# Differential attention with relative position bias, then a gated convolution block

A Trainium2 kernel in raw Bass, and a series of changes to it. Each change is traced through the code, then its result is given.

The kernel streams weight chunks by DMA into a ring of four `w_raw` slots; ACT makes the high part of each, DVE or Pool the low part, and PE multiplies high and low parts into `acc`. Attention runs over four head pairs of 16 slots each: ACT empties `acc` into row buffers, PE transposes and forms scores in `bank_d`, DVE and ACT do the softmax, and DVE writes the gated head outputs into `m_rows`. PE then transposes `m_rows` in `m_fills` for the output projection, and the convolution block follows with its taps on DVE and its own projections. Counting semaphores order all engines; some start with counts granted by Pool memsets, so that the first users of a buffer do not block.

## The inputs

The reference program's inputs, by name, type and shape:

~~~text
x: float32 [1, 256, 2048]
norm_gain: float32 [2, 2048]
final_gain: float32 [2048]
rel_bias: float32 [32, 8]
attn_w_in: float32 [1, 2048, 8192]
attn_w_out: float32 [1, 2048, 2048]
attn_lq1: float32 [1, 128]
attn_lk1: float32 [1, 128]
attn_lq2: float32 [1, 128]
attn_lk2: float32 [1, 128]
attn_head_gain: float32 [1, 8, 256]
conv_w_in: float32 [1, 2048, 6144]
conv_b_in: float32 [1, 6144]
conv_dw: float32 [1, 31, 2048]
conv_dw_b: float32 [1, 2048]
conv_ln_g: float32 [1, 2048]
conv_ln_b: float32 [1, 2048]
conv_w_out: float32 [1, 2048, 2048]
conv_b_out: float32 [1, 2048]
~~~

## The kernel

This version passes the check below. Parts that the changes do not touch are left out, as marked.

~~~python
import math
from contextlib import ExitStack
import numpy as np
import concourse.bass as bass
from concourse import mybir
from concourse.alu_op_type import AluOpType as ALU
F32 = mybir.dt.float32
F32R = mybir.dt.float32r
ACT = mybir.ActivationFunctionType
AX = mybir.AxisListType
P = 128
SEQ = 256
D = 2048
HEADS = 8
HD = 128
VD = 2 * HD
TAPS = 31
BUCKETS = 32
MAX_DIST = 128
EPS = 1e-6
LN_EPS = 1e-5
LAMBDA_INIT = 0.8 - 0.6 * math.exp(-0.3 * 0)
ST = SEQ // P
KT = D // P
GW = 512
CK = 4
NCH = KT // CK
RING = 4
PAIRS = D // GW
REL = 2 * SEQ
BW = SEQ + P
PADW = SEQ + TAPS - 1
HALO = TAPS // 2
CHUNKS_ATT = 4 * NCH * PAIRS
CHUNKS_OUT = CHUNKS_ATT + NCH * PAIRS
CHUNKS_CONV = CHUNKS_OUT + 3 * NCH * PAIRS
CHUNKS = CHUNKS_CONV + NCH * PAIRS
POOL_FROM = CHUNKS_OUT + RING
def bucket_onehot():
    rel = np.arange(-(SEQ - 1), SEQ)
    n = np.abs(rel)
    nb = BUCKETS // 2
    exact = nb // 2
    far = exact + (np.log(np.maximum(n, 1).astype(np.float32) / np.float32(exact))
                   / np.float32(math.log(MAX_DIST / exact)) * np.float32(nb - exact)).astype(np.int32)
    bucket = np.where(rel > 0, nb, 0) + np.where(n < exact, n, np.minimum(far, nb - 1))
    hot = np.zeros((BUCKETS, REL), np.float32)
    hot[bucket, np.arange(rel.size)] = 1.0
    return hot
def build(nc, x, norm_gain, final_gain, rel_bias, attn_w_in, attn_w_out, attn_lq1, attn_lk1, attn_lq2,
          attn_lk2, attn_head_gain, conv_w_in, conv_b_in, conv_dw, conv_dw_b, conv_ln_g, conv_ln_b,
          conv_w_out, conv_b_out, onehot, out):
    with ExitStack() as ctx:
        def sb(name, shape, dt=F32, scope=ctx):
            return scope.enter_context(nc.sbuf_tensor("sb_" + name, shape, dt))
        def psum(name, shape):
            return ctx.enter_context(nc.psum_tensor("ps_" + name, shape, F32))
        def sem(name):
            return ctx.enter_context(nc.semaphore(name))
# ... lines 60 to 68 left out
        small = sb("small", [P, 64])
        grants = sb("grants", [P, 8])
        G_IN, G_CONV, G_HEAD, DW_B, LN_G, LN_B = range(6)
        lam_in = small[:, 0:4]
# ... lines 73 to 113 left out
        with ExitStack() as one:
            uT = sb("uT", [P, KT, PADW], F32, one)
            a_rows = sb("a_rows", [P, ST, GW], F32, one)
            s_rows = sb("s_rows", [P, ST, GW], F32, one)
            z_rows = sb("z_rows", [P, ST, GW], F32, one)
        with ExitStack() as one:
            b_out_bc = sb("b_out_bc", [P, D], F32, one)
            gain_bc = sb("gain_bc", [P, D], F32, one)
            y_rows = sb("y_rows", [P, ST, GW], F32, one)
            junk = sb("junk", [P, ST, GW], F32, one)
        acc = psum("acc", [P, 4, GW])
        bank_a = [psum(f"a{i}", [P, GW]) for i in range(2)]
        bank_d = [psum(f"d{i}", [P, GW]) for i in range(2)]
        line_dram = nc.dram_tensor("line_scratch", (HEADS, REL), F32, kind="Internal").ap()
        windows_dram = nc.dram_tensor("window_scratch", (HEADS, P, BW), F32, kind="Internal").ap()
        landed = [sem(f"chunk_landed{i}") for i in range(RING)]
        hi_ready = sem("hi_ready")
        lo_ready = sem("lo_ready")
        lo_ready_pool = sem("lo_ready_pool")
        w_free = sem("w_free")
        acc_free = sem("acc_free")
        a_full, a_free = sem("a_full"), sem("a_free")
        d_full, d_free = sem("d_full"), sem("d_free")
        split_hi = sem("split_hi")
        consts_ready = sem("consts_ready")
        params_landed, lam_landed, dw_clear = sem("params_landed"), sem("lam_landed"), sem("dw_clear")
        table_landed = sem("table_landed")
        x_landed = [sem(f"x_landed{i}") for i in range(PAIRS)]
        lam_prod_ready, lam_exp_ready = sem("lam_prod_ready"), sem("lam_exp_ready")
        line_stored = sem("line_stored")
        windows_stored = sem("windows_stored")
        bias_landed = sem("bias_landed")
        ss_ready, ms_ready, sd_ready, rstd_ready = (sem("ss_ready"), sem("ms_ready"), sem("sd_ready"),
                                                    sem("rstd_ready"))
        max_ready, exp_done, a_ready = sem("max_ready"), sem("exp_done"), sem("a_ready")
        o_ss_ready, o_ms_ready, o_sd_ready = sem("o_ss_ready"), sem("o_ms_ready"), sem("o_sd_ready")
        m_ready = sem("m_ready")
        dve_done = sem("dve_done")
        conv_bias_landed = [sem(f"conv_bias_landed{i}") for i in range(2)]
        halo_clear = sem("halo_clear")
        h_ready = sem("h_ready")
        gate_ready = sem("gate_ready")
        u_ready = sem("u_ready")
        tap_done = sem("tap_done")
        v_ready = sem("v_ready")
        mean_ready, centered, squared = sem("mean_ready"), sem("centered"), sem("squared")
        sq_used, ln_var, ln_sd, ln_inv_ready = (sem("sq_used"), sem("ln_var"), sem("ln_sd"), sem("ln_inv_ready"))
        normed, silued, gated, s_hi, s_lo = (sem("normed"), sem("silued"), sem("gated"), sem("s_hi"),
                                             sem("s_lo"))
        final_landed = sem("final_landed")
        y_ready_pre, gained = sem("y_ready_pre"), sem("gained")
        y_ready, out_ready, out_ready_act, out_stored = (sem("y_ready"), sem("out_ready"),
                                                         sem("out_ready_act"), sem("out_stored"))
        w_in = attn_w_in[0].rearrange("(kt p) n -> p kt n", p=P)
        w_out = attn_w_out[0].rearrange("(kt p) n -> p kt n", p=P)
        cw_in = conv_w_in[0].rearrange("(kt p) n -> p kt n", p=P)
        cw_out = conv_w_out[0].rearrange("(kt p) n -> p kt n", p=P)
        x_rows = x[0].rearrange("(st p) n -> p st n", p=P)
        out_rows = out[0].rearrange("(st p) n -> p st n", p=P)
        CONV_GROUPS = [(kind, n) for n in range(PAIRS) for kind in "ag"] + [("z", n) for n in range(PAIRS)]
        CONV_COL = {"a": 0, "g": D, "z": 2 * D}
        N_CONV = len(CONV_GROUPS)
        A_START, A_PER_PAIR = 4, 8
        A_CONV = A_START + A_PER_PAIR * PAIRS
        SPLITS = KT // 2
        D_SCORES = SPLITS
        D_M = D_SCORES + 4 * PAIRS
        D_X1 = D_M + SPLITS
        CONV_START, CONV_RATE = 10, 7
        STEPS = [(pair, tap) for pair in range(KT // 2) for tap in range(TAPS)]
        steps_at, done_at = {}, {}
        at = 0
        for i in range(NCH * N_CONV):
            if i >= CONV_START:
                steps_at[i] = STEPS[at:at + CONV_RATE]
                at += CONV_RATE
        assert at >= len(STEPS)
        for i, steps in steps_at.items():
# ... lines 192 to 199 left out
        FILLS = [fill for i in sorted(fills_at) for fill in fills_at[i]]
        def low_part_ready(eng, c):
            if c < POOL_FROM:
                eng.wait_ge(lo_ready, c + 1)
            else:
                eng.wait_ge(lo_ready_pool, c - POOL_FROM + 1)
        def empty_conv_fill(act, kind, n, f, empty_a):
            at_fill = A_CONV + FILLS.index((kind, n, f))
            k = 4 * n + 2 * f
            act.wait_ge(a_full, at_fill + 1)
            if kind == "u":
                act.wait_ge(halo_clear, 2)
                dst = uT[:, k:k + 2, HALO:HALO + SEQ]
            else:
                dst = zT[:, k:k + 2]
            act.activation(dst, bank_a[0][:].rearrange("p (k s) -> p k s", s=SEQ), ACT.Copy
                           ).then_inc(a_free, 1)
# ... lines 217 to 233 left out
        def _(sp):
            def load(c, slot, src):
                sp.dma_start(w_raw[slot][:], src).then_inc(landed[slot], 16)
            for q in range(PAIRS):
                sp.dma_start(xs[:, :, q * GW:(q + 1) * GW], x_rows[:, :, q * GW:(q + 1) * GW]).then_inc(
                    x_landed[q], 16)
                load(q, q, w_in[:, q * CK:(q + 1) * CK, 0:GW])
            def load_pair(j, first):
                for t in range(4):
                    for i in range(NCH):
                        if first and t == 0:
                            continue
                        sp.wait_ge(lo_ready, 16 * j + 4 * t + i - RING + 1)
                        load(0, i, w_in[:, i * CK:(i + 1) * CK, bass.ds(t * D + j * GW, GW)])
                    if t == 0:
                        if first:
                            sp.wait_ge(windows_stored, 16)
                        else:
                            sp.wait_ge(max_ready, 4 * j)
                        sp.dma_start(bias_w[:], windows_dram[bass.ds(j * 2, 2)].rearrange("h p i -> p h i")).then_inc(bias_landed, 16)
            sp.wait_ge(line_stored, 16)
            sp.dma_start(windows_dram, bass.AP(line_dram.tensor, line_dram.offset + P - 1,
                                               [[REL, HEADS], [-1, P], [1, BW]])).then_inc(windows_stored, 16)
            load_pair(0, True)
            with sp.Fori(1, PAIRS) as j:
                load_pair(j, False)
            c = CHUNKS_ATT
            for n in range(PAIRS):
                for i in range(NCH):
                    low_part_ready(sp, c - RING)
                    load(c, i, w_out[:, i * CK:(i + 1) * CK, n * GW:(n + 1) * GW])
                    c += 1
            for g, (kind, n) in enumerate(CONV_GROUPS):
                col = CONV_COL[kind] + n * GW
                for i in range(NCH):
                    low_part_ready(sp, c - RING)
                    load(c, i, cw_in[:, i * CK:(i + 1) * CK, col:col + GW])
                    c += 1
                    if i == 0:
                        if g >= 2:
                            sp.wait_ge(h_ready, 2 * (g - 1))
                        sp.dma_start(bias_bc[g % 2][:], bass.AP(conv_b_in.tensor, conv_b_in.offset + col,
                                                                [[0, P], [1, GW]])
                                     ).then_inc(conv_bias_landed[g % 2], 16)
            for n in range(PAIRS):
                for i in range(NCH):
                    low_part_ready(sp, c - RING)
                    load(c, i, cw_out[:, i * CK:(i + 1) * CK, n * GW:(n + 1) * GW])
                    c += 1
                if n == 0:
                    sp.wait_ge(s_lo, PAIRS)
                    sp.dma_start(b_out_bc[:], bass.AP(conv_b_out.tensor, conv_b_out.offset, [[0, P], [1, D]])
                                 ).then_inc(final_landed, 16)
                    sp.dma_start(gain_bc[:], bass.AP(final_gain.tensor, final_gain.offset, [[0, P], [1, D]])
                                 ).then_inc(final_landed, 16)
            for n in range(PAIRS):
                sp.wait_ge(out_ready, n + 1)
                sp.wait_ge(out_ready_act, n + 1)
                sp.dma_start(out_rows[:, :, n * GW:(n + 1) * GW], xs[:, :, n * GW:(n + 1) * GW]
                             ).then_inc(out_stored, 16)
            sp.wait_ge(out_stored, 16 * PAIRS)
        @block.gpsimd
        def _(pool):
            pool.memset(grants[:, 0:1], 0.0).then_inc(w_free, RING)
            pool.memset(grants[:, 1:2], 0.0).then_inc(acc_free, 4)
            pool.memset(grants[:, 2:3], 0.0).then_inc(a_free, 2)
            pool.memset(grants[:, 3:4], 0.0).then_inc(d_free, 2)
            pool.memset(grants[:, 4:5], 0.0).then_inc(m_ready, 4)
            pool.memset(dw_rows[:], 0.0).then_inc(dw_clear, 1)
            pool.memset(ident[:], 0.0).then_inc(consts_ready, 1)
            pool.memset(ones[:], 1.0).then_inc(consts_ready, 1)
            pool.memset(mean_w[:], 1.0 / D).then_inc(consts_ready, 1)
            pool.wait_ge(consts_ready, 3)
            pool.affine_select(out=ident[:], in_=ident[:], compare_op=ALU.not_equal, fill=1.0, base=0,
                               pattern=[[-1, P]], channel_multiplier=1).then_inc(consts_ready, 1)
            def low_part(c):
                pool.wait_ge(hi_ready, c + 1)
                pool.tensor_tensor(w_lo[c % RING][:], w_raw[c % RING][:], w_hi[c % RING][:].bitcast(F32),
                                   ALU.subtract).then_inc(lo_ready_pool, 1)
            pool.wait_ge(w_free, RING + CHUNKS_OUT)
            pool.memset(uT[:, :, 0:HALO], 0.0).then_inc(halo_clear, 1)
            pool.memset(uT[:, :, HALO + SEQ:PADW], 0.0).then_inc(halo_clear, 1)
            for i in range(NCH * N_CONV):
                c = CHUNKS_OUT + i + RING
                if c < CHUNKS:
                    low_part(c)
                kind, n = CONV_GROUPS[i // NCH]
                if i % NCH == NCH - 1 and kind == "g":
                    pool.wait_ge(gate_ready, 2 * (n + 1))
                    for st in range(ST):
                        pool.tensor_tensor(a_rows[:, st], a_rows[:, st], s_rows[:, st], ALU.mult
                                           ).then_inc(u_ready, 1)
            for c in range(CHUNKS_CONV + RING, CHUNKS):
                low_part(c)
        @block.scalar
        def _(act):
            def high_part(c, slot, turn):
                act.wait_ge(landed[slot], 16 * (turn + 1))
                act.wait_ge(w_free, c + 1)
                act.activation(w_hi[slot][:], w_raw[slot][:], ACT.Copy).then_inc(hi_ready, 1)
            def split_fill(n, f, hi, gain):
                act.wait_ge(d_full, n + 1)
                for e in range(2):
                    kt = 2 * f + e
                    act.activation(hi[:, kt], bank_d[n % 2][:, e * SEQ:(e + 1) * SEQ], ACT.Copy,
                                   scale=vecs[:, gain, kt:kt + 1]).then_inc(split_hi, 1)
            def empty_a(n, par, dst, full=None):
                act.wait_ge(a_full, n + 1)
                act.activation(dst, bank_a[par][:], ACT.Copy).then_inc(a_free, 1)
            for at_row, src in ((0, norm_gain.rearrange("l (k p) -> (l k) p", p=P)),
                                (32, attn_head_gain[0].rearrange("h (k p) -> (h k) p", p=P)),
                                (48, conv_dw_b[0].rearrange("(k p) -> k p", p=P)),
                                (64, conv_ln_g[0].rearrange("(k p) -> k p", p=P)),
                                (80, conv_ln_b[0].rearrange("(k p) -> k p", p=P))):
                act.dma_start(vec_rows[at_row:at_row + src.shape[0], :], src).then_inc(params_landed, 16)
            act.wait_ge(dw_clear, 1)
            act.dma_start(dw_rows[0:TAPS, :], conv_dw[0]).then_inc(params_landed, 16)
            act.dma_start(table[:], rel_bias).then_inc(table_landed, 16)
            act.dma_start(hot[:], onehot).then_inc(table_landed, 16)
            for i, v in enumerate((attn_lq1, attn_lk1, attn_lq2, attn_lk2)):
                act.dma_start(lam_in[:, i:i + 1], v.rearrange("a d -> d a")).then_inc(lam_landed, 16)
            act.wait_ge(a_full, 1)
            act.activation(vecs[:].rearrange("p a k -> p (a k)"), bank_a[0][:, 0:96], ACT.Copy
                           ).then_inc(a_free, 1)
            act.wait_ge(a_full, 2)
            act.activation(dwT[:].rearrange("p k t -> p (k t)"), bank_a[1][:], ACT.Copy).then_inc(a_free, 1)
            act.wait_ge(a_full, 3)
            act.activation(lam_exp, bank_a[0][:, 0:2], ACT.Exp).then_inc(a_free, 1)
            act.wait_ge(a_full, 4)
            act.activation(line[:], bank_a[1][0:HEADS, :], ACT.Copy).then_inc(a_free, 1)
            act.wait_ge(a_free, 2 + 4)
            act.dma_start(line_dram, line[:]).then_inc(line_stored, 16)
            act.activation(vecs[:, G_HEAD, :], vecs[:, G_HEAD, :], ACT.Copy, scale=1.0 - LAMBDA_INIT
                           ).then_inc(lam_exp_ready, 1)
            for q in range(PAIRS):
                for f in (2 * q, 2 * q + 1):
                    split_fill(f, f, act_hi, G_IN)
                high_part(q, q, 0)
            for q in range(PAIRS):
                act.wait_ge(x_landed[q], 16)
            act.wait_ge(line_stored, 16)
            for st in range(ST):
                act.activation(m_rows[:, st], xs[:, st], ACT.Square, accum_out=ss[:, st:st + 1]
                               ).then_inc(ss_ready, 1)
            act.wait_ge(ms_ready, 1)
            act.activation(sd, ms, ACT.Sqrt).then_inc(sd_ready, 1)
            def empty_acc(G, par, dst, func, scale):
                act.wait_ge(w_free, RING + NCH * (G + 1))
                for st in range(ST):
                    act.activation(dst[:, st], acc[:, 2 * par + st], func, scale=scale[:, st:st + 1]
                                   ).then_inc(acc_free, 1)
            def pair_slot(j, i):
                high_part(16 * j + i + RING, i % NCH, 4 * j + i // NCH + 1)
                G, A = 4 * j, A_START + A_PER_PAIR * j
                if i == 3:
                    act.wait_ge(rstd_ready, 2)
                    empty_acc(G, 0, qk_rows, ACT.Copy, rstd_q)
                if i == 5:
                    for f in range(2):
                        empty_a(A + f, f, qT[:, 2 * f:2 * f + 2].rearrange("p a s -> p (a s)"))
                if i == 7:
                    empty_acc(G + 1, 1, qk_rows, ACT.Copy, rstd)
                if i == 9:
                    for f in range(2):
                        empty_a(A + 2 + f, f, kT[:, 2 * f:2 * f + 2].rearrange("p a s -> p (a s)"))
                if i == 11:
                    empty_acc(G + 2, 0, v_rows, ACT.Copy, rstd)
                    for hq in range(4):
                        act.wait_ge(max_ready, 4 * j + hq + 1)
                        for c in range(2):
                            act.activation(probs[:, hq, c], probs[:, hq, c], ACT.Exp,
                                           bias=neg_max[:, 2 * hq + c:2 * hq + c + 1],
                                           accum_out=row_sum[:, 2 * hq + c:2 * hq + c + 1]
                                           ).then_inc(exp_done, 1)
                if i == 13:
                    for h in range(2):
                        empty_a(A + 4 + h, h, aT[:, h].rearrange("p k s -> p (k s)"))
                if i == 14:
                    act.wait_ge(m_ready, 4 * (j + 1))
                    for st in range(ST):
                        empty_a(A + 6 + st, st, o_rows[:, st])
                    act.wait_ge(a_free, 2 + A + 8)
                    for st in range(ST):
                        for h in range(2):
                            act.activation(probs[:, 2 * h + st, 1], o_rows[:, st, h * VD:(h + 1) * VD],
                                           ACT.Square, accum_out=o_ss[:, 2 * st + h:2 * st + h + 1]
                                           ).then_inc(o_ss_ready, 1)
                    act.wait_ge(o_ms_ready, j + 1)
                    act.activation(o_sd, o_ms, ACT.Sqrt).then_inc(o_sd_ready, 1)
                if i == 15:
                    empty_acc(G + 3, 1, g_rows, ACT.Silu, rstd)
            with act.Fori(0, PAIRS) as j:
                for i in range(16):
                    pair_slot(j, i)
            def hi_of(c):
                if c < CHUNKS:
                    high_part(c, c % RING, c // RING)
            def m_fills(i):
                if i < NCH:
                    for f in (2 * i, 2 * i + 1):
                        split_fill(D_M + f, f, act_hi, G_HEAD)
            def x1_fills(n):
                for f in (2 * n, 2 * n + 1):
                    split_fill(D_X1 + f, f, conv_hi, G_CONV)
            m_fills(0)
            for i in range(NCH * PAIRS):
                m_fills(i + 1)
                hi_of(CHUNKS_ATT + i + RING)
                if i % NCH == NCH - 1:
                    n = i // NCH
                    act.wait_ge(acc_free, 4 + 2 * (16 + n + 1))
                    for st in range(ST):
                        act.activation(zT[:, 8 * st + 2 * n:8 * st + 2 * n + 2].rearrange("p k s -> p (k s)"),
                                       xs[:, st, n * GW:(n + 1) * GW], ACT.Square,
                                       accum_out=ss[:, 4 * st + n:4 * st + n + 1]).then_inc(ss_ready, 1)
                if i % NCH == 1 and i > NCH:
                    x1_fills(i // NCH - 1)
# ... lines 451 to 476 left out
            def block_of(t, b):
                return t[:, 4 * b:4 * b + 4, 0:SEQ]
# ... lines 479 to 514 left out
        def _(dve):
            DVE_START, DVE_PER_PAIR = 3, 19
            chain = {"n": 0, "base": 0}
            def link(ins):
                chain["n"] += 1
                ins.then_inc(dve_done, 1)
                dve.wait_ge(dve_done, chain["base"] + chain["n"])
            def low_part(c, slot):
                dve.wait_ge(hi_ready, c + 1)
                dve.tensor_tensor(w_lo[slot][:], w_raw[slot][:], w_hi[slot][:].bitcast(F32), ALU.subtract
                                  ).then_inc(lo_ready, 1)
# ... lines 526 to 538 left out
            def norm_factor(turn, width):
                if width > 1:
                    link(dve.tensor_reduce(ms, ss.rearrange("p (s n) -> p s n", n=width), AX.X, ALU.add))
                    src = ms
                else:
                    src = ss[:, 0:2]
                dve.tensor_scalar(ms, src, 1.0 / D, EPS, ALU.mult, ALU.add).then_inc(ms_ready, 1)
                dve.wait_ge(sd_ready, turn)
                dve.reciprocal(rstd, sd).then_inc(rstd_ready, 1)
# ... lines 548 to 560 left out
            def pair_slot(j, i):
                low_part(16 * j + i + RING, i % NCH)
                if i == 10:
                    dve.wait_ge(bias_landed, 16 * (j + 1))
                    dve.wait_ge(a_full, A_START + A_PER_PAIR * j)
                    for hq in range(4):
                        h, qt = hq // 2, hq % 2
                        n = D_SCORES + 4 * j + hq
                        dve.wait_ge(d_full, n + 1)
                        off = (ST - 1 - qt) * P
                        window = bias_w[:, h, off:off + SEQ].unsqueeze(1).to_broadcast([P, 2, SEQ])
                        dve.tensor_tensor(probs[:, hq], bank_d[hq % 2][:].rearrange("p (c s) -> p c s", c=2),
                                          window, ALU.add).then_inc(d_free, 1)
                        dve.wait_ge(d_free, 2 + n + 1)
                        link(dve.tensor_reduce(row_max[:, 2 * hq:2 * hq + 2], probs[:, hq], AX.X, ALU.max))
                        dve.tensor_scalar(neg_max[:, 2 * hq:2 * hq + 2], row_max[:, 2 * hq:2 * hq + 2], -1.0,
                                          None, ALU.mult).then_inc(max_ready, 1)
                if i == 12:
                    dve.wait_ge(exp_done, 8 * (j + 1))
                    link(dve.reciprocal(row_inv, row_sum))
                    link(dve.tensor_scalar(row_inv[:, 1:8:2], row_inv[:, 1:8:2], neg_lam, None, ALU.mult))
                    for hq in range(4):
                        link(dve.tensor_scalar(probs[:, hq, 0], probs[:, hq, 0],
                                               row_inv[:, 2 * hq:2 * hq + 1], None, ALU.mult))
                        dve.scalar_tensor_tensor(probs[:, hq, 0], probs[:, hq, 1],
                                                 row_inv[:, 2 * hq + 1:2 * hq + 2], probs[:, hq, 0],
                                                 ALU.mult, ALU.add).then_inc(a_ready, 1)
                if i == 14:
                    dve.wait_ge(o_ss_ready, 4 * (j + 1))
                    dve.tensor_scalar(o_ms, o_ss, 1.0 / VD, EPS, ALU.mult, ALU.add).then_inc(o_ms_ready, 1)
                if i == 15:
                    dve.wait_ge(o_sd_ready, j + 1)
                    link(dve.reciprocal(o_rstd, o_sd))
                    dve.wait_ge(acc_free, 4 + 2 * (4 * j + 4))
                    for st in range(ST):
                        for h in range(2):
                            dve.scalar_tensor_tensor(
                                m_rows[:, st, bass.ds(j * GW + h * VD, VD)], o_rows[:, st, h * VD:(h + 1) * VD],
                                o_rstd[:, 2 * st + h:2 * st + h + 1], g_rows[:, st, h * VD:(h + 1) * VD],
                                ALU.mult, ALU.mult).then_inc(m_ready, 1)
            DVE_START = chain["n"]
            DVE_PER_PAIR = 4 + 2 + 4 + 1
# ... lines 603 to 608 left out
            def m_fills(i):
                if i < NCH:
                    for f in (2 * i, 2 * i + 1):
                        split_fill(D_M + f, KT, f, act_hi, act_lo, G_HEAD)
            def x1_fills(n):
                for f in (2 * n, 2 * n + 1):
                    split_fill(D_X1 + f, 2 * KT, f, conv_hi, conv_lo, G_CONV)
# ... lines 616 to 621 left out
                if i % NCH == NCH - 1:
                    n = i // NCH
                    dve.wait_ge(w_free, RING + CHUNKS_ATT + i + 1)
                    for st in range(ST):
                        cols = xs[:, st, n * GW:(n + 1) * GW]
                        dve.tensor_tensor(cols, acc[:, 2 * (n % 2) + st], cols, ALU.add).then_inc(acc_free, 1)
                if i % NCH == 1 and i > NCH:
                    x1_fills(i // NCH - 1)
            dve.wait_ge(ss_ready, ST + 2 * PAIRS)
            norm_factor(2, PAIRS)
            def step(pair, tap):
                s = pair * TAPS + tap
                for e in range(2):
                    k = 2 * pair + e
                    out_ = bank_d[e][:, 0:SEQ]
                    src = uT[:, k, tap:tap + SEQ]
                    if tap == 0:
                        if pair:
                            dve.wait_ge(v_ready, 2 * (pair - 1) + e + 1)
                        if e == 0:
                            fill = FILLS.index(("u", pair // 2, pair % 2))
                            dve.wait_ge(a_free, 2 + A_CONV + fill + 1)
                        dve.tensor_scalar(out_, src, dwT[:, k, 0:1], vecs[:, DW_B, k:k + 1], ALU.mult, ALU.add
                                          ).then_inc(tap_done, 1)
                    else:
                        dve.wait_ge(tap_done, 2 * s + e - 1)
                        dve.scalar_tensor_tensor(out_, src, dwT[:, k, tap:tap + 1], out_, ALU.mult, ALU.add
                                                 ).then_inc(tap_done, 1)
            for i in range(NCH * N_CONV):
                if i == 0:
                    x1_fills(PAIRS - 1)
                if i % NCH == NCH - 1:
                    g = i // NCH
                    kind, n = CONV_GROUPS[g]
                    rows = {"a": a_rows, "g": s_rows, "z": z_rows}[kind]
                    dve.wait_ge(w_free, RING + CHUNKS_OUT + i + 1)
                    if g == 0:
                        dve.wait_ge(rstd_ready, 3)
                    dve.wait_ge(conv_bias_landed[g % 2], 16 * (g // 2 + 1))
                    if kind in "ag" and n:
                        dve.wait_ge(a_full, A_CONV + FILLS.index(("u", n - 1, 1)) + 1)
                    if kind == "z" and n:
                        dve.wait_ge(a_full, A_CONV + FILLS.index(("z", n - 1, 1)) + 1)
                    for st in range(ST):
                        dve.scalar_tensor_tensor(rows[:, st], acc[:, 2 * (g % 2) + st], rstd[:, st:st + 1],
                                                 bias_bc[g % 2][:], ALU.mult, ALU.add).then_inc(h_ready, 1)
                for pair, tap in steps_at.get(i, ()):
                    step(pair, tap)
            def block_of(t, b):
                return t[:, 4 * b:4 * b + 4, 0:SEQ]
            def over_tiles(t):
                return t.unsqueeze(1).to_broadcast([P, 4, SEQ])
            dve.wait_ge(mean_ready, 1)
            for b in range(PAIRS):
                dve.tensor_tensor(block_of(uT, b), block_of(uT, b), over_tiles(bank_a[1][:, 0:SEQ]),
                                  ALU.subtract).then_inc(centered, 1)
            dve.wait_ge(sq_used, PAIRS)
            dve.tensor_scalar(ln_tmp[:], bank_a[0][:, 0:SEQ], LN_EPS, None, ALU.add).then_inc(ln_var, 1)
            dve.wait_ge(ln_sd, 1)
            dve.reciprocal(ln_inv[:], ln_tmp[:]).then_inc(ln_inv_ready, 1)
            dve.wait_ge(ln_inv_ready, 1)
            dve.wait_ge(a_free, 2 + A_CONV + len(FILLS))
            for b in range(PAIRS + 2):
                if b < PAIRS:
                    dve.tensor_tensor(block_of(uT, b), block_of(uT, b), over_tiles(ln_inv[:]), ALU.mult
                                      ).then_inc(normed, 1)
                if 1 <= b <= PAIRS:
                    dve.wait_ge(silued, 4 * b)
                    dve.tensor_tensor(block_of(uT, b - 1), block_of(uT, b - 1), block_of(zT, b - 1), ALU.mult
                                      ).then_inc(gated, 1)
                if b >= 2:
                    dve.wait_ge(s_hi, b - 1)
                    dve.tensor_tensor(block_of(conv_lo, b - 2), block_of(uT, b - 2),
                                      block_of(conv_hi, b - 2).bitcast(F32), ALU.subtract).then_inc(s_lo, 1)
            dve.wait_ge(final_landed, 32)
            for n in range(PAIRS):
                for st in range(ST):
# ... lines 699 to 718 left out
        def _(pe):
            def turn(dst, src, rows=P):
                return pe.transpose(dst, src, ident[0:rows, 0:rows])
            def free_a(n):
                pe.wait_ge(a_free, n + 1)
            def free_d(n):
                pe.wait_ge(d_free, n + 1)
# ... lines 726 to 739 left out
            def fill_features(n, rows, f):
                free_d(n)
                for e in range(2):
                    for st in range(ST):
                        kt = 2 * f + e
                        ins = turn(bank_d[n % 2][:, e * SEQ + st * P:e * SEQ + (st + 1) * P],
                                   rows[:, st, kt * P:(kt + 1) * P])
                ins.then_inc(d_full, 1)
# ... lines 748 to 751 left out
            def project(i, par, hi, lo):
                for k in range(CK):
                    kt = i * CK + k
                    for st in range(ST):
                        into = acc[:, 2 * par + st]
                        left_hi, left_lo = hi[:, kt, st * P:(st + 1) * P], lo[:, kt, st * P:(st + 1) * P]
                        pe.matmul(into, left_hi, w_hi[i][:, k], start=(kt == 0), stop=False)
                        pe.matmul(into, left_hi, w_lo[i][:, k], start=False, stop=False)
                        ins = pe.matmul(into, left_lo, w_hi[i][:, k], start=False, stop=(kt == KT - 1))
                ins.then_inc(w_free, 1)
            def pair_slot(j, i):
                t, A = i // NCH, A_START + A_PER_PAIR * j
                pe.wait_ge(lo_ready, 16 * j + i + 1)
                if i % NCH == 0:
                    pe.wait_ge(acc_free, 2 * (4 * j + t + 1))
                project(i % NCH, t % 2, act_hi, act_lo)
                if i in (5, 9):
                    pe.wait_ge(acc_free, 4 + 2 * (4 * j + (i - 1) // 4))
                    for f in range(2):
                        n = A + (0 if i == 5 else 2) + f
                        free_a(n)
                        for c in range(2):
                            for st in range(ST):
                                ins = turn(bank_a[f][:, c * SEQ + st * P:c * SEQ + (st + 1) * P],
                                           qk_rows[:, st, (2 * f + c) * HD:(2 * f + c + 1) * HD])
                        ins.then_inc(a_full, 1)
                if i == 10:
                    pe.wait_ge(a_free, 2 + A + 4)
                    for hq in range(4):
                        h, qt = hq // 2, hq % 2
                        free_d(D_SCORES + 4 * j + hq)
                        for c in range(2):
                            ins = pe.matmul(bank_d[hq % 2][:, c * SEQ:(c + 1) * SEQ],
                                            qT[:, 2 * h + c, qt * P:(qt + 1) * P], kT[:, 2 * h + c],
                                            start=True, stop=True)
                        ins.then_inc(d_full, 1)
                if i == 13:
                    pe.wait_ge(a_ready, 4 * (j + 1))
                    for h in range(2):
                        free_a(A + 4 + h)
                        for kt in range(ST):
                            for qt in range(ST):
                                ins = turn(bank_a[h][:, kt * SEQ + qt * P:kt * SEQ + (qt + 1) * P],
                                           probs[:, 2 * h + qt, 0, kt * P:(kt + 1) * P])
                        ins.then_inc(a_full, 1)
                if i == 14:
                    pe.wait_ge(acc_free, 4 + 2 * (4 * j + 3))
                    pe.wait_ge(a_free, 2 + A + 6)
                    for qt in range(ST):
                        free_a(A + 6 + qt)
                        for h in range(2):
                            for kt in range(ST):
                                ins = pe.matmul(bank_a[qt][:, h * VD:(h + 1) * VD],
                                                aT[:, h, kt, qt * P:(qt + 1) * P],
                                                v_rows[:, kt, h * VD:(h + 1) * VD],
                                                start=(kt == 0), stop=(kt == ST - 1))
                        ins.then_inc(a_full, 1)
            with pe.Fori(0, PAIRS) as j:
                for i in range(16):
                    pair_slot(j, i)
            def m_fills(i):
                if i < NCH:
                    pe.wait_ge(m_ready, 4 + 4 * (i + 1))
                    for f in (2 * i, 2 * i + 1):
                        fill_features(D_M + f, m_rows, f)
            def x1_fills(n):
                pe.wait_ge(acc_free, 4 + 2 * (16 + n + 1))
                for f in (2 * n, 2 * n + 1):
                    fill_features(D_X1 + f, xs, f)
            m_fills(0)
            for i in range(NCH * PAIRS):
                c, n = CHUNKS_ATT + i, i // NCH
                m_fills(i + 1)
                if i < NCH:
                    pe.wait_ge(d_free, 2 + D_M + 2 * (i + 1))
                pe.wait_ge(lo_ready, c + 1)
                if i % NCH == 0:
                    pe.wait_ge(acc_free, 2 * (16 + n + 1))
                project(i % NCH, n % 2, act_hi, act_lo)
                if i % NCH == 1 and i > NCH:
                    x1_fills(n - 1)
            means = iter(range(KT // 2))
            last_mean = [0]
            def mean_of(pair):
                pe.wait_ge(v_ready, 2 * (pair + 1))
                for e in range(2):
                    k = 2 * pair + e
                    ins = pe.matmul(bank_a[1][:, 0:SEQ], mean_w[:], uT[:, k, 0:SEQ], start=(k == 0),
                                    stop=(k == KT - 1))
                if k == KT - 1:
                    ins.then_inc(mean_ready, 1)
            mean_at = {}
            for i, pairs in done_at.items():
                mean_at.setdefault(i + 2, []).extend(pairs)
            for i in range(NCH * N_CONV):
                c, g = CHUNKS_OUT + i, i // NCH
                low_part_ready(pe, c)
                if i < NCH:
                    pe.wait_ge(d_free, 2 + D_X1 + 2 * (i + 1))
                if i % NCH == 0:
                    pe.wait_ge(acc_free, 2 * (20 + min(g, 2) + 1)) if g < 2 else pe.wait_ge(h_ready, 2 * (g - 1))
# ... lines 853 to 886 left out
_INS = ["x", "norm_gain", "final_gain", "rel_bias", "attn_w_in", "attn_w_out", "attn_lq1", "attn_lk1",
        "attn_lq2", "attn_lk2", "attn_head_gain", "conv_w_in", "conv_b_in", "conv_dw", "conv_dw_b",
        "conv_ln_g", "conv_ln_b", "conv_w_out", "conv_b_out"]
def kernel(**inputs):
# ... lines 891 to 894 left out
    for name in _INS + ["onehot"]:
        a = np.ascontiguousarray(inputs[name]) if name in inputs else bucket_onehot()
        arrays[f"in_{name}"] = a
        args.append(nc.dram_tensor(f"in_{name}", a.shape, mybir.dt.from_np(a.dtype), kind="ExternalInput").ap())
    args.append(nc.dram_tensor("out_x", (1, SEQ, D), F32, kind="ExternalOutput").ap())
# ... lines 900 to 903 left out
~~~

## The check

Each version is built for the chip and then run in the instruction-level simulator with its race detector on. The run must end, and the outputs must be finite and agree with the reference within bounds. A version can fail by a data race (a PSUM bank conflict among them), a semaphore race, a deadlock, NaN or inf, wrong values, a read of memory that it has not written, or a refusal by the build. The simulator fills memory that was never written with NaN and refuses most reads of bytes that still belong to an earlier tile.

## Change 1, to the kernel above

~~~diff
--- before.py
+++ after.py
@@ -298,7 +298,6 @@
             pool.memset(grants[:, 1:2], 0.0).then_inc(acc_free, 4)
             pool.memset(grants[:, 2:3], 0.0).then_inc(a_free, 2)
             pool.memset(grants[:, 3:4], 0.0).then_inc(d_free, 2)
-            pool.memset(grants[:, 4:5], 0.0).then_inc(m_ready, 4)
             pool.memset(dw_rows[:], 0.0).then_inc(dw_clear, 1)
             pool.memset(ident[:], 0.0).then_inc(consts_ready, 1)
             pool.memset(ones[:], 1.0).then_inc(consts_ready, 1)
@@ -409,7 +408,7 @@
                     for h in range(2):
                         empty_a(A + 4 + h, h, aT[:, h].rearrange("p k s -> p (k s)"))
                 if i == 14:
-                    act.wait_ge(m_ready, 4 * (j + 1))
+                    act.wait_ge(m_ready, 4 * j)
                     for st in range(ST):
                         empty_a(A + 6 + st, st, o_rows[:, st])
                     act.wait_ge(a_free, 2 + A + 8)
@@ -811,7 +810,7 @@
                     pair_slot(j, i)
             def m_fills(i):
                 if i < NCH:
-                    pe.wait_ge(m_ready, 4 + 4 * (i + 1))
+                    pe.wait_ge(m_ready, 4 * (i + 1))
                     for f in (2 * i, 2 * i + 1):
                         fill_features(D_M + f, m_rows, f)
             def x1_fills(n):
~~~

The change removes the Pool memset that granted four counts to `m_ready` and lowers ACT's and PE's waits on that semaphore by four. Two things are to be checked: whether ACT's wait for `4 * j` holds its writes to `o_rows` until DVE's reads for the previous pair are done, and whether PE's wait for `4 * (i + 1)` covers DVE's writes of the `m_rows` columns that `m_fills(i)` transposes.

DVE's slot 15 runs four `dve.scalar_tensor_tensor` per pair. Each reads `o_rows`, writes 256 columns of `m_rows` and ends in `.then_inc(m_ready, 1)`. The Trainium skill's page "PSUM — Partial Sum Buffer" says that such an update fires on completion and that VectorE's queue is strict FIFO, so without the grant pair `j - 1` ends at count `4 * j`. ACT waits for that count before `empty_a(A + 6 + st, st, o_rows[:, st])`: 0 at `j = 0`, which has no earlier reader, and 12 at `j = 3`. DVE's slot 15 of pair `j - 1` needs `o_sd_ready` at `j` and `acc_free` at `4 + 8 * j`, both raised by ACT in pair `j - 1`, so no circle forms.

`m_fills(i)` takes `f` as `2 * i` and `2 * i + 1`, so `kt` runs from `4 * i` to `4 * i + 3`: columns `512 * i` to `512 * i + 511`. DVE writes exactly these in pair `i`, as counts `4 * i + 1` to `4 * i + 4`. PE's `4 * (i + 1)` contains all four, and its last value, 16, is the sum over four pairs.

Verdict: it passes the check.

Result: the version passed the check.

## Change 2, to the kernel above

~~~diff
--- before.py
+++ after.py
@@ -811,7 +811,7 @@
                     pair_slot(j, i)
             def m_fills(i):
                 if i < NCH:
-                    pe.wait_ge(m_ready, 4 + 4 * (i + 1))
+                    pe.wait_ge(m_ready, 4 * (i + 1))
                     for f in (2 * i, 2 * i + 1):
                         fill_features(D_M + f, m_rows, f)
             def x1_fills(n):
~~~

The change lowers PE's wait on `m_ready` in `m_fills` from `4 + 4 * (i + 1)` to `4 * (i + 1)` and keeps Pool's grant of four. Two things are to be checked: whether the count awaited includes DVE's four writes of pair `i` into `m_rows`, and whether PE's other waits order the last pair's `m_rows` writes before `fill_features` reads them.

Pool's grant supplies four counts of `m_ready`, and DVE adds four per pair in slot 15. The awaited `4 * (i + 1)` is then the grant plus pairs 0 to `i - 1`: 4 for `m_fills(0)`, 16 for `m_fills(3)`. Pair `i`'s four writes are not in it, so other waits must order them.

For pairs 0 to 2, PE's slot 13 of pair 3 waits for `a_ready` at 16. DVE raises that in slot 12 of pair 3, behind slot 15 of pair 2, and the Trainium skill's page "PSUM — Partial Sum Buffer" calls VectorE's queue strict FIFO.

Pair 3's columns are read by `m_fills(3)`, in trip `i = 2`. Trips 0 and 1 have already waited for `d_free` at 28 and 30, since `D_M` is 24. The last score, fill 23, brings `d_free` to 26, as `dve.wait_ge(d_free, 2 + n + 1)` shows, so 28 needs fills 24 and 25 emptied. That wait admits `project` to `act_lo`, which DVE's `m_fills` handles behind its pair slots, hence after the last `m_rows` write.

Verdict: it passes the check.

Result: the version passed the check.

## Change 3, to the kernel above

~~~diff
--- before.py
+++ after.py
@@ -409,7 +409,7 @@
                     for h in range(2):
                         empty_a(A + 4 + h, h, aT[:, h].rearrange("p k s -> p (k s)"))
                 if i == 14:
-                    act.wait_ge(m_ready, 4 * (j + 1))
+                    act.wait_ge(m_ready, 4 * j)
                     for st in range(ST):
                         empty_a(A + 6 + st, st, o_rows[:, st])
                     act.wait_ge(a_free, 2 + A + 8)
~~~

The change lowers ACT's wait on `m_ready` at `i == 14` from `4 * (j + 1)` to `4 * j` and keeps Pool's grant of four. Two things are to be checked: whether DVE's previous-pair reads of `o_rows` are ordered before `empty_a` overwrites it, by this wait or by ACT's earlier `max_ready` waits, and whether the same reads of `g_rows` are ordered before `empty_acc` rewrites it.

DVE raises `m_ready` four times per pair in slot 15, and Pool adds four. At `j = 3` the awaited 12 is the grant plus pairs 0 and 1, so pair 2's four reads of `o_rows` lie outside it. ACT's slot 11, ahead of slot 14, waits for `max_ready` at `4 * j + hq + 1`, 13 to 16 at `j = 3`. DVE raises these in slot 10 of pair `j`, behind slot 15 of pair `j - 1`. VectorE's queue is strict FIFO on the Trainium skill's page "PSUM — Partial Sum Buffer", so the earlier reads are over when ACT reaches `empty_a`. Pair 0 has no earlier reader.

The same four instructions read `g_rows`, which ACT rewrites in slot 15 by `empty_acc(G + 3, 1, g_rows, ACT.Silu, rstd)`. By then ACT has passed the `max_ready` waits and slot 14's `act.wait_ge(o_ms_ready, j + 1)`, which DVE raises in slot 14 of pair `j`. Both lie behind the reads. PE's `4 + 4 * (i + 1)` still discounts the grant, and a lower ACT wait holds nothing back.

Verdict: it passes the check.

Result: the version passed the check.

## Change 4, on top of change 1

~~~diff
--- before.py
+++ after.py
@@ -298,6 +298,7 @@
             pool.memset(grants[:, 1:2], 0.0).then_inc(acc_free, 4)
             pool.memset(grants[:, 2:3], 0.0).then_inc(a_free, 2)
             pool.memset(grants[:, 3:4], 0.0).then_inc(d_free, 2)
+            pool.memset(grants[:, 4:5], 0.0).then_inc(m_ready, 4)
             pool.memset(dw_rows[:], 0.0).then_inc(dw_clear, 1)
             pool.memset(ident[:], 0.0).then_inc(consts_ready, 1)
             pool.memset(ones[:], 1.0).then_inc(consts_ready, 1)
~~~

The change puts back the Pool memset that adds four to `m_ready`, while ACT's wait stays at `4 * j` and PE's at `4 * (i + 1)`. Two things are to be checked: whether ACT's writes to `o_rows` still follow DVE's reads for the previous pair, and whether PE's `m_fills(i)` still reads `m_rows` only after DVE's four writes of pair `i`.

With the memset back, four counts of `m_ready` come from Pool. ACT's `4 * j` then covers DVE's slot 15 only up to pair `j - 2`. ACT's slot 11, before slot 14, waits for `max_ready` from `4 * j + 1` to `4 * j + 4`. DVE raises these in slot 10 of pair `j`, behind slot 15 of pair `j - 1` on VectorE's strict FIFO queue. The reads of `o_rows` are thus over before `empty_a` overwrites it.

PE's `4 * (i + 1)` likewise covers pairs 0 to `i - 1`, one short of the pair that `m_fills(i)` reads. Pairs 0 to 2 are ordered by PE's slot 13 of pair 3: `a_ready` at 16 comes from DVE's slot 12 of that pair, behind slot 15 of pair 2. Pair 3 is read by `m_fills(3)` in trip `i = 2`, after trip 0 waited for `d_free` at `2 + D_M + 2`, 28. The scores end at 26, so 28 needs fills 24 and 25 emptied. That wait guards `project`'s read of `act_lo`, the output of DVE's `m_fills`, which stands behind all its pair slots.

Verdict: it passes the check.

Result: the version passed the check.
